# A change to a kernel

A Trainium2 kernel in raw Bass. Each change is traced through the code before it is run; then its result is given, and at the end why.

## The inputs

From the reference program:

~~~python
D_MODEL = 2048
BATCH = 1
SEQ = 512
DEPTH = 2
DEC_BATCH = 8
DEC_SEQ = 1
PAST_LEN = 512
PAGE_SIZE = 128
N_META = 16
NORM_EPS = 1e-6
POOL_WIDTH = D_MODEL // 2
POOL_WINDOWS = (2, 4, 8, 16)
POOL_GROUP = POOL_WIDTH // len(POOL_WINDOWS)
POOL_CTX = max(POOL_WINDOWS) - 1
ATTN_WIDTH = D_MODEL // 2
DA_HEADS = 8
DA_VDIM = ATTN_WIDTH // DA_HEADS
DA_QKDIM = DA_VDIM // 2
DA_SCALE = DA_QKDIM ** -0.5
ROT_DIM = DA_QKDIM // 4
ROPE_THETA = 500000.0
LAMBDA_INIT = 0.8 - 0.6 * math.exp(-0.3 * 0)
Q_BLOCK = 128
EVEN_SPLITS = [POOL_WIDTH, 2 * POOL_WIDTH, 2 * POOL_WIDTH + ATTN_WIDTH,
               2 * POOL_WIDTH + 2 * ATTN_WIDTH, 2 * POOL_WIDTH + 3 * ATTN_WIDTH]
EVEN_IN = 2 * POOL_WIDTH + 4 * ATTN_WIDTH
GLA_HEADS = 4
GLA_KW = D_MODEL // 2
GLA_VW = D_MODEL
GLA_KDIM = GLA_KW // GLA_HEADS
GLA_VDIM = GLA_VW // GLA_HEADS
GLA_RANK = 16
GLA_TAU = 16.0
GLA_CHUNK = 64
ODD_SPLITS = [GLA_KW, 2 * GLA_KW, 2 * GLA_KW + GLA_VW, 2 * GLA_KW + 2 * GLA_VW]
~~~

The reference program's inputs, by name, type and shape:

~~~text
x_prompt: float32 [1, 512, 2048]
x_sample: float32 [8, 1, 2048]
cache_k: float32 [40, 128, 8, 128]
cache_v: float32 [40, 128, 8, 128]
state_pool: float32 [8, 15, 1024]
state_gla: float32 [8, 4, 256, 512]
page_table: int32 [8, 4]
meta_tokens: float32 [16, 2048]
pre_norm_0: float32 [2048]
post_norm_0: float32 [2048]
w_in_0: float32 [2048, 6144]
pool_w_0: float32 [4, 256, 256]
pool_scale_0: float32 [1024]
lambda_q1_0: float32 [64]
lambda_k1_0: float32 [64]
lambda_q2_0: float32 [64]
lambda_k2_0: float32 [64]
subln_0: float32 [128]
w_out_0: float32 [2048, 2048]
pre_norm_1: float32 [2048]
post_norm_1: float32 [2048]
w_in_1: float32 [2048, 6160]
gla_wa2_1: float32 [16, 1024]
gla_ba_1: float32 [1024]
gla_norm_1: float32 [512]
w_out_1: float32 [2048, 2048]
~~~

## The kernel

This version passes the check below. Parts that the changes do not touch are left out, as marked.

~~~python
from contextlib import ExitStack
import numpy as np
import concourse.bass as bass
from concourse import mybir
F32 = mybir.dt.float32
F32R = mybir.dt.float32r
I32 = mybir.dt.int32
ALU = mybir.AluOpType
ACT = mybir.ActivationFunctionType
AX = mybir.AxisListType
P = 128
D = 2048
KT = D // P
HC = KT // 2
META, SEQ, NB = 16, 512, 8
TP = META + SEQ
T = TP + NB
TH = T // 2
TT = 4
TAIL = TP - TT * P
TB = T - TT * P
EPS = 1e-6
NH, PAIRS = 8, 4
# ... lines 24 to 26 left out
CTX = 15
GH, GK, GV, RANK, TAU = 4, 256, 512, 16, 16.0
SUB = 32
PRE0, POST0, PRE1, POST1, PSC, BA, GN, SUBG, SUBG8 = 0, 16, 32, 48, 64, 72, 80, 84, 85
# ... lines 31 to 38 left out
    def __init__(self, sem, phases, by=1):
        self.sem, self.by, self.start, self.names, start = sem, by, {}, {}, 0
# ... lines 41 to 46 left out
    def before(self, phase, name, i=0):
# ... lines 48 to 54 left out
PAIR_TILES = ["qA", "kA", "qB", "kB", "vA", "gA", "vB", "gB", "u0", "u1", "p0", "p1"]
# ... lines 56 to 80 left out
ATTN = [f"{t}A" for t in range(5)] + ["0B", "1B", "s"] + [f"{t}B" for t in range(2, 5)]
SCORES = [x for x in ATTN if x != "s"]
N_OUT0 = len(PAIR_TILES) * PAIRS
# ... lines 84 to 89 stand in the diff
def constants():
    ident = np.eye(P)
    causal = np.where(np.arange(P)[None, :] <= np.arange(P)[:, None], 0.0, -1e30)
    rot = np.zeros((P, P))
    rows = np.arange(P) % 64
    for r in range(P):
        if rows[r] < 8:
            rot[r + 8, r] = -1.0
        elif rows[r] < 16:
            rot[r - 8, r] = 1.0
    pos = np.concatenate([np.arange(TP), np.full(NB, 512)]).astype(np.float64)
    inv = 500000.0 ** (-(np.arange(8) * 2.0) / 16)
    ang = pos[None, :] * inv[rows % 8][:, None]
    on = (rows < 16)[:, None]
    cos, sin = np.where(on, np.cos(ang), 1.0), np.where(on, np.sin(ang), 0.0)
    tail = np.zeros((P, 16 + 16 + 2 + 16 + 2))
    for m in range(2):
        for t in range(TAIL):
            r = TAIL * m + t
            tail[r, t] = 1.0
            tail[r, 16:32] = np.where(np.arange(TAIL) <= t, 0.0, -1e30)
            tail[r, 32 + m] = 1.0
# ... lines 112 to 118 stand in the diff
    lower = (np.arange(P)[:, None] <= np.arange(P)[None, :]).astype(float)
    fold = (np.arange(P)[:, None] % 32 == np.arange(NB)[None, :]).astype(float)
    lower = np.concatenate([lower, fold], 1)
    return [np.ascontiguousarray(a, dtype=np.float32) for a in (both, first, lower)]
def build(nc, A, O, n_both, n_first, n_second):
    y_prompt, y_sample, k_prompt, v_prompt, pool_prompt, gla_prompt, k_sample, v_sample, pool_sample, gla_sample = O
    ctx = ExitStack()
    with ctx:
        def sb(name, shape, dt=F32, where=ctx):
            return where.enter_context(nc.sbuf_tensor(name, shape, dt))
        def sem(name):
            return ctx.enter_context(nc.semaphore(name))
        h_dram = nc.dram_tensor("h_residual", [2, KT, P, T], F32, kind="Internal").ap()
        q_dram = nc.dram_tensor("q_sample_rows", [PAIRS, NB, 2 * P], F32, kind="Internal").ap()
        sn_dram = nc.dram_tensor("new_key_scores", [PAIRS, NB, 4], F32, kind="Internal").ap()
        vs_dram = nc.dram_tensor("v_sample_rows", [GH, NB, GV], F32, kind="Internal").ap()
        xhi = sb("xhi", [P, KT, T], F32R)
        xlo = sb("xlo", [P, KT, T], F32R)
        mix = sb("mix", [P, KT, T])
        wraw = sb("wraw", [P, 2, HC, P])
        whi = sb("whi", [P, 4, HC, P], F32R)
        wlo = sb("wlo", [P, 4, HC, P], F32R)
        both = sb("both", [P, n_both])
        cols = sb("cols", [P, 96])
        rstd = sb("rstd", [P, 2, TH])
# ... lines 144 to 150 stand in the diff
        proj = [ctx.enter_context(nc.psum_tensor(f"proj{i}", [P, 2, 512], F32)) for i in range(2)]
        score = ctx.enter_context(nc.psum_tensor("score", [P, 1024], F32))
        scratch = [ctx.enter_context(nc.psum_tensor(f"scratch{i}", [P, 512], F32)) for i in range(2)]
        banks = [proj[0][:, 0, :], proj[0][:, 1, :], proj[1][:, 0, :], proj[1][:, 1, :],
# ... lines 155 to 157 left out
        s_xin = [sem(f"s_xin{i}") for i in range(5)]
        s_xt = sem("s_xt")
        s_xd, s_xa = sem("s_xd"), sem("s_xa")
# ... lines 161 to 166 stand in the diff
        s_ss, s_rstd = sem("s_ss"), sem("s_rstd")
        s_hst, s_hld = sem("s_hst"), sem("s_hld")
        s_yt, s_hn = sem("s_yt"), sem("s_hn")
# ... lines 170 to 243 left out
        stage = ExitStack()
# ... lines 245 to 247 left out
        stage = ExitStack()
        sb0 = lambda name, shape, dt=F32: sb(name, shape, dt, stage)
        first = sb0("first", [P, n_first])
# ... lines 251 to 287 left out
        stage = ExitStack()
# ... lines 289 to 293 left out
        stage = ExitStack()
# ... lines 295 to 316 left out
        sst = [sb1(f"sst{i}", [P, 2, GV]) for i in range(2)]
        vb = [sb1(f"vb{i}", [P, GV]) for i in range(2)]
        stage.close()
# ... lines 320 to 325 stand in the diff
        def wchunk(w, col, kc, width=P):
            return w[kc * HC * P:(kc + 1) * HC * P, bass.ds(col, width)].rearrange("(k p) n -> p k n", p=P)
        def pair_col(i, g):
# ... lines 329 to 334 left out
        def y_buffer(i):
            i %= 15
            return wraw[:, i // 2, 4 * (i % 2):4 * (i % 2) + 4, :] if i < 4 else ybuf[:, i - 4]
        def pieces(i):
            two = [(scratch[0][:], scratch[1][:]), (proj[1][:, 0, :], proj[1][:, 1, :]),
                   (proj[0][:, 0, :], proj[0][:, 1, :]), (score[:, 0:512], score[:, 512:1024])]
            return two[i % 4]
        block = ctx.enter_context(nc.Block())
        @block.sync
        def _(sp):
# ... lines 345 to 350 stand in the diff
            sp.dma_start(xin[0][0:META, :], mt).then_inc(s_xin[0], 16)
            sp.dma_start(xin[0][META:P, :], xp[0:P - META, :]).then_inc(s_xin[0], 16)
            sp.dma_start(xin[4][0:TAIL, :], xp[SEQ - TAIL:SEQ, :]).then_inc(s_xin[4], 16)
            sp.dma_start(xin[4][TAIL:TB, :], xs).then_inc(s_xin[4], 16)
# ... lines 355 to 360 left out
            sp.wait_ge(s_xa, 6)
            sp.wait_ge(s_tok, 5)
            sp.wait_ge(s_cols, 1)
            sp.dma_start(first[:], A["first"]).then_inc(s_c0, 16)
            sp.dma_start(pages[:], A["page_table"].rearrange("b (o n) -> o (b n)", o=1)).then_inc(s_c0, 16)
            for i, name in enumerate(("lambda_q1_0", "lambda_k1_0", "lambda_q2_0", "lambda_k2_0")):
                sp.dma_start(lam4[:, i, :], A[name].rearrange("(o n) -> o n", o=1).to_broadcast([P, 64])).then_inc(s_c0, 16)
            ck = A["cache_k"].rearrange("n p h e -> n p (h e)")
            cv = A["cache_v"].rearrange("n p h e -> n p (h e)")
            def pair(g, skip=0):
# ... lines 371 to 373 left out
                def fetch(cache, b, ready, src=None):
                    src = src or pages_of(cache, b)
                    sp.wait_ge(*ready)
                    for pg in range(NPG):
                        sp.dma_start(kv[b % KB][:, pg, :], src[pg]).then_inc(s_kv[b % KB], 16)
                def fetch_q(b):
                    sp.dma_start(qb[b % KB][:], q_dram[bass.ds(g, 1), b, :].to_broadcast([P, 2 * P])).then_inc(s_qb[b % KB], 16)
                for c in range(skip, 24):
# ... lines 382 to 400 left out
                    if skip and c == 5:
                        sp.dma_start(h_dram[0].rearrange("k p t -> p k t"), mix[:]).then_inc(s_hst, 16)
                    if c == 13:
                        dst = sn_dram[bass.ds(g, 1)].rearrange("o b c -> (o b) c")
                        sp.wait_ge(s_snr, g + 2)
                        sp.dma_start(dst, small2[TAIL:TB, 0:4]).then_inc(s_sns, 16)
                    if c == 14:
                        src = sn_dram[bass.ds(g, 1)].rearrange("o b (c e) -> (o b c) e", e=1)
                        sp.wait_ge(s_sns, g * 16 + 16)
                        sp.dma_start(small2[0:4 * NB, 40:41], src).then_inc(s_sn, 16)
# ... lines 411 to 421 left out
            def head(s):
                for c in range(24):
                    load(N_HEAD + c // 2 + 12 * s, c % 2, w_in1, head_col(c // 2, s))
                    if c == 2:
                        sp.wait_ge(s_hn, KT)
                        src = A["gla_wa2_1"][:, bass.ds((s + 1) * GK - GK, GK)]
                        sp.wait_ge(*freed_back("head", "G11", s))
                        sp.dma_start(wa2[:], src).then_inc(s_wa2, 16)
# ... lines 430 to 434 left out
            for i in range(20):
# ... lines 436 to 443 left out
                else:
                    sp.dma_start(yp[SEQ - TAIL:SEQ, f], cut(0, TAIL)).then_inc(s_yout[i < 5], 16)
                    sp.dma_start(ys[:, f], cut(TAIL, TB)).then_inc(s_yout[i < 5], 16)
# ... lines 447 to 451 left out
        def _(pool):
            def lo(c, slot, width=P):
                kc = slot % 2
                pool.wait_ge(s_hi, c + 1)
                pool.tensor_tensor(wlo[:, slot, :, 0:width], wraw[:, kc, :, 0:width],
                                   whi[:, slot, :, 0:width].bitcast(F32), ALU.subtract).then_inc(s_lo, 1)
# ... lines 458 to 464 left out
            pool.sem_inc(s_lo, 2)
# ... lines 466 to 472 left out
            def out_proj(r, n0, i, par, last=False, narrow=False):
                n, slot = n0 + 2 * i + par, (2 * (n0 + par) + 2) % 4
# ... lines 475 to 497 left out
            for par in range(2):
                out_proj(3, N_OUT1, 0, par)
            with pool.Fori(1, KT // 2 - 1) as i:
                for par in range(2):
                    out_proj(3, N_OUT1, i, par)
            out_proj(3, N_OUT1, KT // 2 - 1, 0)
            out_proj(3, N_OUT1, KT // 2 - 1, 1, last=True)
        @block.scalar
        def _(act):
            chain = Chain(s_a, act)
            def split(n, kc, par, width=P):
# ... lines 509 to 514 stand in the diff
                act.activation(sq_of[j] if src.shape[1] == T else (tz, te)[j][:], src, ACT.Square).then_inc(s_sq, 1)
            def finish_rms(r):
                act.wait_ge(s_ss, r + 1)
                chain.link(act.activation(rstd[:], score2[:, :, 0:TH], ACT.Ln, scale=1.0 / D, bias=eps))
                act.activation(rstd[:], rstd[:], ACT.Exp, scale=-0.5).then_inc(s_rstd, 1)
            act.preload_act_table_set("natural_log_exp_and_others")
            for name, r, n in (("pre_norm_0", PRE0, 16), ("post_norm_0", POST0, 16), ("pre_norm_1", PRE1, 16),
# ... lines 522 to 525 left out
            act.sem_inc(s_tile, 2)
            act.sem_inc(s_fa, 2)
            for s_credit in (s_kout, s_qk, s_snr, *s_vout, s_uout, exp_done.sem, *s_sout, s_gout):
                act.sem_inc(s_credit, 1)
            squares = [x[:].rearrange("p k t -> p (k t)")[:, a:a + D] for x, a in ((xhi, 0), (xhi, D), (xhi, 2 * D), (xhi, 3 * D), (xlo, 0))]
            for i in range(1, 20, 2):
# ... lines 532 to 536 left out
                if i < 12:
                    act.wait_ge(s_xt, i + 1)
                    act.copy(mix[:, 4 * kq:4 * kq + 4, tt * P:tt * P + w],
                             banks[i % 8].rearrange("p (k t) -> p k t", k=4)[:, :, 0:w]).then_inc(s_xa, 1)
# ... lines 541 to 543 left out
            act.wait_ge(s_xa, 6)
            act.wait_ge(s_cols, 1)
            for k in range(KT):
                act.activation(xhi[:, k, :], mix[:, k, :], ACT.Copy, scale=cols[:, PRE0 + k:PRE0 + k + 1]).then_inc(s_xhi, 1)
# ... lines 548 to 555 left out
            def sigmoid(phase, name, n, i):
                act.wait_ge(s_evac, n + 3)
# ... lines 558 to 560 left out
            def x_hi(stage, a, b):
                for i in range(a, b):
                    k = X_ORDER[stage][i]
                    if i == 0:
                        act.wait_ge(s_tile, (N_OUT0 if stage == "out0" else N_OUT1) + 2)
                        act.wait_ge(*(free_d.at("pair", "PO11", PAIRS - 2) if stage == "out0" else (s_head, GH - 1)))
# ... lines 567 to 574 left out
                    act.activation(xhi[:, k, :], mix[:, k, :], ACT.Copy).then_inc(s_xhi, 1)
            def pair(g, last=False):
                n0 = 12 * g
                def k_rows(hb):
# ... lines 579 to 581 left out
                    act.copy(ktok[:], bank_of("pair", "KT0" + x)[:].rearrange("p (t e) -> p t e", t=TT)).then_inc(s_fa, 1)
# ... lines 583 to 585 left out
                    act.copy(qk_tok[0:TB, :, hb, :], bank_of("pair", "KT1" + x)[0:TB, 0:2 * P].rearrange("p (a e) -> p a e", a=2)).then_inc(s_fa, 1)
# ... lines 587 to 589 left out
                    act.dma_start(k_sample[:, 0, bass.ds(h, 1), :].rearrange("b o e -> b (o e)"), qk_tok[TAIL:TB, 1, hb, :]).then_inc(s_qk, 16)
                    act.dma_start(q_dram[bass.ds(g, 1), :, hb * P:(hb + 1) * P].rearrange("o b e -> (o b) e"), qk_tok[TAIL:TB, 0, hb, :]).then_inc(s_qk, 16)
                def v_rows(hb):
# ... lines 593 to 595 left out
                    act.copy(vtok[hb][:, 0:TT, :], bank_of("pair", "VT0" + x)[:].rearrange("p (t e) -> p t e", t=TT)).then_inc(s_fa, 1)
                    act.wait_ge(*full.at("pair", "VT1" + x, g))
                    act.copy(vtok[hb][0:TB, TT, :], bank_of("pair", "VT1" + x)[0:TB, 0:P]).then_inc(s_fa, 1)
# ... lines 599 to 601 left out
                    act.dma_start(v_sample[:, 0, bass.ds(h, 1), :].rearrange("b o e -> b (o e)"), vtok[hb][TAIL:TB, TT, :]).then_inc(s_vout[hb], 16)
# ... lines 603 to 616 left out
                def o_rstd(hb):
                    x, half = "AB"[hb], TP // 2
                    for a in range(2):
                        act.wait_ge(*full.at("pair", f"SS{a}{x}", g))
                        act.activation(pd[:, a * half:(a + 1) * half], bank_of("pair", f"SS{a}{x}")[:, 0:half], ACT.Ln,
                                       scale=1.0 / P, bias=eps).then_inc(s_fa, 1)
                    act.wait_ge(*free_a.at("pair", f"SS1{x}", g))
# ... lines 624 to 630 stand in the diff
                        act.dma_start(pw[:], A["pool_w_0"][bass.ds(g, 1)].rearrange("o (c p) d -> p (o c) d", p=P)).then_inc(s_pw, 16)
                    if s == 5: k_rows(0)
                    if s == 9: k_rows(1)
# ... lines 634 to 646 left out
                    if s == 21:
                        act.wait_ge(*full.at("pair", "UT", g))
                        act.wait_ge(s_uout, 32 * g + 1)
                        act.copy(utok[0:TB, :], bank_of("pair", "UT")[0:TB, 0:256]).then_inc(s_fa, 1)
                        act.wait_ge(*free_a.at("pair", "UT", g))
                        act.dma_start(pool_prompt[0, :, bass.ds(g * 256, 256)], utok[1:TAIL, :]).then_inc(s_uout, 16)
                        act.dma_start(pool_sample[:, CTX - 1, bass.ds(g * 256, 256)], utok[TAIL:TB, :]).then_inc(s_uout, 16)
# ... lines 654 to 670 left out
                if last:
                    x_hi("out0", 2, 5)
# ... lines 673 to 677 left out
            pair(PAIRS - 1, last=True)
            x_hi("out0", 5, KT)
            for s_out, n in ((s_kout, 32), (s_qk, 96), (s_vout[0], 48), (s_vout[1], 48), (s_uout, 32)):
# ... lines 681 to 691 stand in the diff
                with act.Fori(1, KT // 2 - 1) as i:
                    for par in range(2):
                        out_proj(r, n0, i, par)
                out_proj(r, n0, KT // 2 - 1, 0)
                out_proj(r, n0, KT // 2 - 1, 1, last=not narrow, narrow=narrow)
# ... lines 697 to 699 left out
            out_stage(1, N_OUT0, True)
            split(N_HEAD, 0, 1)
            split(N_HEAD, 1, 1)
            finish_rms(1)
            for k in range(KT):
                act.wait_ge(s_hn, k + 1)
                act.dma_start(h_dram[1, k], mix[:, k, :]).then_inc(s_hst, 16)
                act.activation(xhi[:, k, :], mix[:, k, :], ACT.Copy, scale=cols[:, PRE1 + k:PRE1 + k + 1]).then_inc(s_xhi, 1)
# ... lines 708 to 711 left out
            def head(s, last_head=False):
# ... lines 713 to 734 left out
                def o_rows(c):
                    c0, w = c * P, P if c < TT else TAIL
                    act.wait_ge(*full.at("head", f"OC{c}", s))
                    act.copy(og[:, :, c0:c0 + w], bank_of("head", f"OC{c}")[:, 0:4 * w].rearrange("p (v t) -> p v t", v=4)).then_inc(s_fa, 1)
                def v_rows(j):
                    act.wait_ge(*full.at("head", f"VT0{j}", s))
                    act.copy(gv[:, 0:TT, j * P:(j + 1) * P], bank_of("head", f"VT0{j}")[:].rearrange("p (t e) -> p t e", t=TT)).then_inc(s_fa, 1)
                    act.wait_ge(*full.at("head", f"VT1{j}", s))
                    act.copy(gv[0:TB, TT, j * P:(j + 1) * P], bank_of("head", f"VT1{j}")[0:TB, 0:P]).then_inc(s_fa, 1)
                def fetch_s(b):
# ... lines 745 to 748 left out
                    act.dma_start(vb[i][:], vs_dram[bass.ds(s, 1), b, :].to_broadcast([P, GV])).then_inc(s_vb[i], 16)
# ... lines 750 to 755 left out
                def store_s(b):
                    i = b % 2
                    act.wait_ge(s_snew, 8 * s + b + 1)
# ... lines 759 to 764 stand in the diff
                    if c == 4:
                        act.wait_ge(s_refs, s + 1)
                        act.activation(elast[:], lastr[:], ACT.Exp)
                        act.activation(eg[:], gb[:, :, TP:T], ACT.Exp, scale=1.0 / TAU).then_inc(s_last, 1)
                    if c in (2, 4, 6, 8): v_rows((c - 2) // 2)
                    if c == 9:
                        act.wait_ge(*free_a.at("head", "VT13", s))
                        act.dma_start(vs_dram[bass.ds(s, 1)].rearrange("o b v -> (o b) v"), gv[TAIL:TB, TT, :]).then_inc(s_vs, 16)
# ... lines 773 to 835 left out
            def turned_h(i):
                w = P if i % 5 < TT else TB
# ... lines 838 to 840 left out
                act.copy(y_buffer(i)[0:w], pieces(i)[1][0:w].rearrange("p (k e) -> p k e", k=4)).then_inc(s_hc, 1)
# ... lines 842 to 849 left out
        def _(pe):
            def matmul(out, lhsT, rhs, start=True, stop=True):
# ... lines 852 to 870 stand in the diff
                pe.wait_ge(s_evac, n + 1)
                for i, kt in enumerate(X_ORDER[stage]):
                    kc, k = kt // HC, kt % HC
# ... lines 874 to 887 stand in the diff
                    matmul(score2[:, a, 0:TH], ones, acc[:, a * TH:(a + 1) * TH], stop=False)
                pe.wait_ge(s_sq, KT * r)
                for a in range(2):
                    last = matmul(score2[:, a, 0:TH], ones, te[:, a, :], start=False)
                last.then_inc(s_ss, 1)
                pe.wait_ge(s_ss, r + 1)
                pe.sem_inc(s_acc, 1)
            pe.wait_ge(s_const, 16)
            for i in range(20):
                tt, kq = TILE_ORDER[i // 4], i % 4
                w = P if tt < TT else TB
# ... lines 899 to 904 left out
                if i >= 8:
                    pe.wait_ge((s_xd, s_xa)[i % 2], (i - 8) // 2 + 1)
# ... lines 907 to 914 left out
            def pair(g):
# ... lines 916 to 926 left out
                def run(op):
# ... lines 928 to 950 left out
                    if kind in ("RQ", "RK"):
                        a = int(op[2])
                        pe.wait_ge(s_c0, 96)
                        pe.wait_ge(s_evac, n0 + 2 * hb + (kind == "RK") + 3)
# ... lines 955 to 964 left out
                    elif kind == "VT":
                        pe.wait_ge(s_evac, n0 + 4 + 2 * hb + 3)
# ... lines 967 to 993 left out
                    elif kind == "SS":
                        a, half = int(op[2]), TP // 2
# ... lines 996 to 1003 left out
                    elif op == "UT":
                        pe.wait_ge(s_evac, n0 + 9 + 3)
# ... lines 1006 to 1059 left out
            def out_proj(n0, stage):
                first_tile(n0, n0 % 2, stage)
                for n in range(n0 + 1, n0 + KT):
                    for kc in range(2):
# ... lines 1064 to 1069 stand in the diff
            pe.wait_ge(*free_d.before("head", BY_DVE["head"][0], 0))
            pe.wait_ge(s_lo, 2 * N_LR + 4)
            for k in range(KT):
                pe.wait_ge(s_sq, KT + k + 1)
                for a in range(2):
                    last = matmul(score2[:, a, 0:TH], ones, (tz, te)[k % 2][:, a, :], start=k == 0, stop=k == KT - 1)
                last.then_inc(s_acc, 1)
                pe.wait_ge(s_x, X_SPLIT["in1"] + k + 1)
                w = (k // HC, k % HC)
                for a in range(2):
                    x, out = slice(a * TH, (a + 1) * TH), scratch[a][0:RANK, 0:TH]
                    matmul(out, wlo[:, w[0], w[1], 0:RANK], xhi[:, k, x], start=k == 0, stop=False)
                    matmul(out, whi[:, w[0], w[1], 0:RANK], xlo[:, k, x], start=False, stop=False)
                    lr = matmul(out, whi[:, w[0], w[1], 0:RANK], xhi[:, k, x], start=False, stop=k == KT - 1)
                if k == KT - 1:
                    lr.then_inc(s_tile, 1)
# ... lines 1086 to 1095 stand in the diff
            def head(s):
                n0 = N_HEAD + 12 * s
                def job(name):
# ... lines 1099 to 1107 left out
                def run(op):
# ... lines 1109 to 1125 left out
                    elif kind == "VT":
                        j = int(op[3])
                        pe.wait_ge(s_evac, n0 + j + 3)
# ... lines 1129 to 1201 left out
            for i in range(2):
                if i == 1:
                    pe.wait_ge(s_evac, N_OUT1 + KT + 1)
# ... lines 1205 to 1207 left out
            for i in range(20):
                if i in (2, 15):
                    pe.wait_ge(s_evac, N_OUT1 + KT + 2)
# ... lines 1211 to 1218 left out
                turned(pieces(i)[0], i, mix).then_inc(s_fT, 1)
        @block.vector
        def _(dve):
            chain = Chain(s_vc, dve)
# ... lines 1223 to 1229 stand in the diff
                    dve.scalar_tensor_tensor(out=dst, in0=src, scalar=scale, in1=rstd[:], op0=ALU.mult, op1=ALU.mult).then_inc(s_evac, 1)
                dve.wait_ge(s_evac, n + 3)
            def x_lo(stage, a, b, scale_col=None):
                for i in range(a, b):
                    k = X_ORDER[stage][i]
                    dve.wait_ge(s_xhi, X_SPLIT[stage] + i + 1)
                    if scale_col is None:
                        dve.tensor_tensor(xlo[:, k, :], mix[:, k, :], xhi[:, k, :].bitcast(F32), ALU.subtract).then_inc(s_x, 1)
# ... lines 1238 to 1244 stand in the diff
            dve.sem_inc(s_init, 1)
            for i in list(range(0, 12, 2)) + list(range(12, 20)):
                tt, kq = TILE_ORDER[i // 4], i % 4
                w = P if tt < TT else TB
                dve.wait_ge(s_xt, i + 1)
                dve.tensor_copy(mix[:, 4 * kq:4 * kq + 4, tt * P:tt * P + w],
                                banks[i % 8].rearrange("p (k t) -> p k t", k=4)[:, :, 0:w]).then_inc(s_xd, 1)
                if i == 4:
                    dve.wait_ge(s_v, 1)
                    link(dve.tensor_copy(cols[:, 0:85], banks[7][:, 0:85]))
                    dve.tensor_scalar(cols[:, SUBG8:SUBG8 + 1], cols[:, SUBG:SUBG + 1], 1.0 - LAM_INIT, None, ALU.mult).then_inc(s_cols, 1)
                    dve.wait_ge(s_cols, 1)
            x_lo("in0", 0, 12, PRE0)
# ... lines 1258 to 1260 left out
            dve.wait_ge(s_tok, 6)
            for tt in range(TT + 1):
                w = P if tt < TT else TB
# ... lines 1264 to 1269 stand in the diff
            dve.tensor_copy(rstd[:], score2[:, :, 0:TH]).then_inc(s_rstd, 1)
            dve.memset(qblk[:], 0.0)
            dve.memset(pds[:], 0.0)
            dve.memset(ub[:, :, 0:META], 0.0)
            dve.wait_ge(s_lam, 2)
            link(dve.tensor_tensor(lam[:, 0:1], lam[:, 6:7], lam[:, 7:8], ALU.subtract))
            link(dve.tensor_scalar(lam[:, 1:2], lam[:, 0:1], LAM_INIT, -1.0, ALU.add, ALU.mult))
# ... lines 1277 to 1280 left out
            def pair(g):
                n0 = 12 * g
                os = small[:, 32:48]
                def gate(name, dst):
                    dve.wait_ge(*sigmoid_ready.at("pair", name, g))
                    link(dve.tensor_tensor(dst, tzf, tef, ALU.mult))
                def rope_start(n, dst):
                    evac(n, n % 2, tz[:])
                    link(dve.tensor_tensor(dst[:], tzf, cos, ALU.mult))
                def rope_end(op, x, dst):
                    for a in range(2):
                        c = slice(a * TH, (a + 1) * TH)
                        dve.wait_ge(*full.at("pair", f"{op}{a}{x}", g))
                        dve.tensor_tensor(te[:, a, :], bank_of("pair", f"{op}{a}{x}")[:, 0:TH], sin[:, c], ALU.mult).then_inc(s_fd, 1)
# ... lines 1295 to 1324 left out
                def probs_out(t, hb):
                    x, buf = "AB"[hb], pdT[(5 * hb + t) % 2]
                    dve.wait_ge(*full.at("pair", f"PT{t}{x}", g))
                    src = bank_of("pair", f"PT{t}{x}")
                    if t < TT:
                        dve.tensor_copy(buf[:, 0:(t + 1) * P], src[:, 0:(t + 1) * P]).then_inc(s_fd, 1)
                    else:
                        dve.tensor_copy(buf[:, 0:TT * TAIL], src[:, 0:TT * TAIL])
                        dve.tensor_copy(buf[0:TAIL, TT * TAIL:(TT + 1) * TAIL], src[0:TAIL, TT * TAIL:(TT + 1) * TAIL]).then_inc(s_fd, 1)
# ... lines 1334 to 1352 left out
                def own_key_scores():
# ... lines 1354 to 1356 left out
                    dve.tensor_reduce(small2[0:TB, 0:4], tef[0:TB, 0:2 * P].rearrange("p (m d) -> p m d", d=64), AX.X, ALU.add).then_inc(s_snr, 1)
                def pooled_rows():
                    w = 2 << g
                    dve.wait_ge(*full.at("pair", "SG", g))
                    src = bank_of("pair", "SG")[:, 0:2 * NB * CTX].rearrange("p (b r) -> p b r", r=CTX)
                    dve.tensor_reduce(small[:, 16:32], src[:, :, CTX - (w - 1):CTX], AX.X, ALU.add).then_inc(s_fd, 1)
                def window_means():
                    w = 2 << g
                    dve.wait_ge(*full.at("pair", "UT", g))
                    for j in range(2):
                        u = ub[:, j, 0:META + TP]
                        src, x = u, 1
                        for step in range(g + 1):
                            dst = win[step % 2]
# ... lines 1371 to 1373 left out
                            src, x = dst, 2 * x
# ... lines 1375 to 1409 left out
                def sample_values():
                    dve.wait_ge(*full.at("pair", "W", g))
                    src = bank_of("pair", "W").rearrange("p (i n) -> p i n", i=2)
# ... lines 1413 to 1428 left out
                for s in range(24):
# ... lines 1430 to 1479 left out
                    if s == 22:
                        value_rows(1)
                        gate("p0", mix[:, 2 * g, :])
                        pooled_out(0)
                    if s == 23:
                        last_pair = g == PAIRS - 1
                        if last_pair:
                            x_lo("out0", 0, 2)
                        sample_values()
                        if last_pair:
                            x_lo("out0", 2, 4)
                        mix_head(1)
                        sample_mix()
                        if last_pair:
                            dve.sem_inc(s_mix, 1)
                        gate("p1", mix[:, 2 * g + 1, :])
                        pooled_out(1)
# ... lines 1497 to 1502 stand in the diff
                        k = 2 * i + par
# ... lines 1504 to 1510 stand in the diff
            def add_residual(r, k):
                dve.wait_ge(s_yt, r * KT + k + 1)
                dve.wait_ge(s_hld, 16 * r + 16)
                dve.tensor_tensor(mix[:, k, :], mix[:, k, :], hbuf[:, k, :], ALU.add).then_inc(s_hn, 1)
            out_stage(1, N_OUT0, POST0)
            dve.wait_ge(s_rstd, 2)
            dve.sem_inc(s_evac, 1)
            for k in range(KT + 2):
                if k < KT:
                    scaled(0, k)
                if 1 <= k <= KT:
# ... lines 1522 to 1527 stand in the diff
            dve.wait_ge(s_tile, N_LR + 3)
            for a in range(2):
                dve.tensor_tensor(lrT[:, a * TH:(a + 1) * TH], scratch[a][0:RANK, 0:TH], rstd[0:RANK, a, :], ALU.mult).then_inc(s_lr, 1)
            dve.wait_ge(s_c1, 16)
            dve.wait_ge(s_hst, 16 + 16 * KT)
            def head(s, last_head=False):
                n0 = N_HEAD + 12 * s
                def two(buf, j):
                    return buf[:, j, :].rearrange("p (a t) -> p a t", a=2)
                def gate(v):
                    dve.wait_ge(*sigmoid_ready.at("head", f"g{v}", s))
                    link(dve.tensor_tensor(tile_at(mix, 4 * s + v), tzf, tef, ALU.mult))
                def decay_logits(j):
# ... lines 1541 to 1545 left out
                    dve.sem_inc(s_zg, 1)
# ... lines 1547 to 1564 left out
                def distances(c):
# ... lines 1566 to 1569 left out
                    else:
                        x = gb[:, :, TT * P:TP]
                        dve.tensor_tensor(eq[:, :, 0:TAIL], x, x[:, :, 7:8].to_broadcast([P, 2, TAIL]), ALU.subtract).then_inc(dq_ready.sem, 1)
# ... lines 1573 to 1586 left out
                def masked(c):
                    w = P if c < TT else TAIL
                    src = bank_of("head", f"SK{c}")
# ... lines 1590 to 1594 left out
                    dve.tensor_copy(kd[0:w, :], src[0:w, P:3 * P]).then_inc(s_fd, 1)
                def update(c):
                    for j in range(2):
                        dve.wait_ge(*full.at("head", f"SU{c}{j}", s))
                        src = bank_of("head", f"SU{c}{j}")
                        if c == 0:
                            dve.tensor_copy(state[:, j, :], src[:]).then_inc(s_fd, 1)
# ... lines 1602 to 1612 left out
                for c in range(24):
                    tile, done_tile = c // 2, c % 2 == 1
                    kind = HEAD_TILES[tile]
                    if done_tile:
                        par = (1 + tile) % 2
# ... lines 1618 to 1677 left out
                for v in range(4):
                    link(dve.scalar_tensor_tensor(out=og[:, v, :], in0=og[:, v, :], scalar=cols[:, GN + v:GN + v + 1], in1=r, op0=ALU.mult, op1=ALU.mult))
                    m = tile_at(mix, 4 * s + v)
                    last = dve.tensor_tensor(m, m, og[:, v, :], ALU.mult)
                    if v < 3:
                        link(last)
                        if last_head:
                            dve.sem_inc(s_mix, 1)
                            x_lo("out1", 7 + v, 8 + v)
# ... lines 1687 to 1689 left out
                chain.enter(s, HEAD_LINKS)
                head(s)
                chain.leave(GH - 1)
# ... lines 1693 to 1698 stand in the diff
            for i in range(20):
                tt = i % 5
                w = P if tt < TT else TB
# ... lines 1702 to 1727 left out
~~~

## The check

Each version is built for the chip and then run in the instruction-level simulator with its race detector on. The run must end, and the outputs must be finite and agree with the reference within bounds. A version can fail by a data race, a semaphore race, a deadlock, NaN or inf, wrong values, a read of memory that it has not written, or a refusal by the build. The simulator fills memory that was never written with NaN and refuses most reads of bytes that still belong to an earlier tile. The race detector takes semaphore waits and drains, with what follows from them, as order. Queue order serves between TensorE's matmuls and transposes, except in the row-tile case below; on another engine it does not order a compute instruction's write after an earlier compute instruction's read, whatever the distance. It also counts as data races, when nothing orders them, two engines on one PSUM bank and 32-partition quadrant, reads included; two matmuls from different row tiles of one tiling mode into one bank and quadrant; and two Pool instructions in which different Q7 cores both read or both write the same 16 partitions, the cores being counted from each operand's start partition. A wait on an engine's compute instruction covers its earlier compute instructions. Most reads of SBUF or PSUM bytes last written under another tensor's name are refused, padding included.

## Change 1, to the kernel above

~~~diff
--- before.py
+++ after.py
@@ -84,6 +84,11 @@
 N_LR = N_OUT0 + KT
 N_HEAD = N_LR + 1
 N_OUT1 = N_HEAD + len(HEAD_TILES) * GH
+FIRST_TILES = (0, N_OUT0, N_OUT1)
+def tail_count(n):
+    return n + 1 if isinstance(n, int) and n < N_LR else n
+def raw_halves_after(n):
+    return 1 + (4 if n + 1 == N_LR else 2 if n + 1 in FIRST_TILES else 0)
 X_SPLIT = {"in0": 0, "out0": KT, "in1": 2 * KT, "out1": 3 * KT}
 X_ORDER = {"in0": list(range(KT)), "out0": [0, 1, 2, 3, 4, 5, 8, 9, 10, 11, 12, 13, 6, 14, 15, 7],
            "in1": list(range(KT)), "out1": list(range(KT))}
@@ -112,7 +117,8 @@
     for r in range(4 * NB):
         tail[r, 34 + r // 2] = 1.0
         tail[r, 50 + r % 2] = 1.0
-    both = np.concatenate([ident, np.ones((P, P))], 1)
+    stack = (np.arange(P)[:, None] % 32 == np.arange(TB)[None, :]).astype(float)
+    both = np.concatenate([ident, np.ones((P, P)), stack], 1)
     first = np.concatenate([causal, rot, cos, sin, tail], 1)
     count = np.stack([1.0 / np.minimum(w, np.arange(16) + 1) for w in (2, 4, 8, 16)]).reshape(1, 64)
     first = np.concatenate([first, np.repeat(count, P, 0)], 1)
@@ -144,7 +150,9 @@
         tz = sb("tz", [P, 2, TH])
         te = sb("te", [P, 2, TH])
         stat = sb("stat", [P, 32])
-        ident, ones = both[:, 0:P], both[:, P:2 * P]
+        xtail = sb("xtail", [P, KT, TB])
+        parts = sb("parts", [P, P])
+        ident, ones, stack = both[:, 0:P], both[:, P:2 * P], both[:, 2 * P:2 * P + TB]
         tzf = tz[:].rearrange("p a t -> p (a t)")
         tef = te[:].rearrange("p a t -> p (a t)")
         rstdf = rstd[:].rearrange("p a t -> p (a t)")
@@ -161,6 +169,8 @@
         s_raw = [sem("s_raw0"), sem("s_raw1")]
         s_hi, s_lo = sem("s_hi"), sem("s_lo")
         s_tile = sem("s_tile")
+        s_xtail, s_rawread = sem("s_xtail"), sem("s_rawread")
+        s_parts, s_pcopy = sem("s_parts"), sem("s_pcopy")
         s_evac = sem("s_evac")
         s_xhi, s_x = sem("s_xhi"), sem("s_x")
         s_sq, s_acc = sem("s_sq"), sem("s_acc")
@@ -320,6 +330,10 @@
         w_in0, w_out0, w_in1, w_out1 = A["w_in_0"], A["w_out_0"], A["w_in_1"], A["w_out_1"]
         eps, one = stat[:, 0:1], stat[:, 1:2]
         score2 = score[:].rearrange("p (b n) -> p b n", b=2)
+        def tile_out(par):
+            return proj[par][:].rearrange("p b n -> p (b n)")[:, 0:T].rearrange("p (a t) -> p a t", a=2)
+        def parts_of(par):
+            return proj[par][:, 1, P:2 * P]
         sq_of = [tzf, tef]
         def tile_at(buf, i, a=0, b=T):
             return buf[:, bass.ds(i, 1), a:b].rearrange("p o t -> p (o t)")
@@ -345,6 +359,7 @@
             def load(n, kc, w, col, width=P):
                 src = wchunk(w, col, kc, width)
                 sp.wait_ge(s_lo, 2 * n + kc + 1)
+                sp.wait_ge(s_rawread, 2 * n + kc + 1)
                 sp.dma_start(wraw[:, kc, :, 0:width], src).then_inc(s_raw[kc], 16)
             xp, xs, mt = A["x_prompt"][0], A["x_sample"].rearrange("b s d -> (b s) d"), A["meta_tokens"]
             sp.dma_start(both[:], A["both"]).then_inc(s_const, 16)
@@ -509,6 +524,9 @@
                 act.wait_ge(s_raw[kc], n * 16 + 16)
                 act.wait_ge(s_tile, n + 1)
                 act.activation(whi[:, 2 * par + kc, :, 0:width], wraw[:, kc, :, 0:width], ACT.Copy).then_inc(s_hi, 1)
+            def copy_parts(count, par):
+                act.wait_ge(s_parts, count)
+                act.copy(parts[:], parts_of(par)).then_inc(s_pcopy, 1)
             def square(r, j, k, src, ready=None):
                 if not (isinstance(k, int) and r == 1 and k < 2):
                     act.wait_ge(s_acc, (r - 1) * KT + k - 1)
@@ -624,7 +642,11 @@
                     act.activation(pd[:, 0:TP], pd[:, 0:TP], ACT.Exp, scale=-0.5).then_inc(ro_ready.sem, 1)
                 for s in range(24):
                     tile = (s + 2) // 2
+                    if s % 2 == 0 and s:
+                        copy_parts(n0 + s // 2 + 1, (s // 2) % 2)
                     split(n0 + tile, s % 2, tile % 2)
+                    if s == 0:
+                        copy_parts(n0 + 1, 0)
                     if s == 3:
                         act.wait_ge(*free_d.before("pair", BY_DVE["pair"][0], g))
                         act.dma_start(spool[:], A["state_pool"][:, :, bass.ds(g * 256, 256)].rearrange("b r c -> (b r) c")).then_inc(s_sg, 16)
@@ -681,11 +703,16 @@
                 act.wait_ge(s_out, n * PAIRS + 1)
             def out_proj(r, n0, i, par, last=False, narrow=False):
                 n = n0 + 2 * i + par
+                first = par == 0 and isinstance(i, int) and i == 0
+                if not first:
+                    copy_parts(n0 - (n0 > N_LR) + 2 * i + par + 1, (n0 + par) % 2)
                 if not last:
                     for kc in range(2):
                         split(n + 1, kc, (n0 + par + 1) % 2, RANK if narrow else P)
+                if first:
+                    copy_parts(n0 - (n0 > N_LR) + 1, n0 % 2)
                 act.wait_ge(s_tile, n + 3)
-                square(r, par, 2 * i + par, proj[(n0 + par) % 2][:, :, 0:TH])
+                square(r, par, 2 * i + par, tile_out((n0 + par) % 2))
             def out_stage(r, n0, narrow):
                 for par in range(2):
                     out_proj(r, n0, 0, par)
@@ -759,6 +786,8 @@
                     act.dma_start(gla_sample[b, bass.ds(s, 1)].rearrange("o (j p) v -> p (o j) v", p=P), sst[i][:]).then_inc(s_sout[i], 16)
                 for c in range(24):
                     tile = (c + 2) // 2
+                    if c % 2 == 0:
+                        copy_parts(n0 + c // 2, (1 + c // 2) % 2)
                     split(n0 + tile, c % 2, (tile + 1) % 2)
                     if c == 2: decay_logs(0)
                     if c == 3: decay_logs(1)
@@ -852,19 +881,47 @@
                 return pe.matmul(out, lhsT, rhs, start=start, stop=stop, skip_group_check=True)
             def transpose(out, x):
                 return pe.transpose(out, x, ident[0:x.shape[0], 0:x.shape[0]])
+            MAIN = slice(0, TT * P)
+            def products(out, slot, k, kt, x, start, stop):
+                matmul(out, wlo[:, slot, k, :], xhi[:, kt, x], start=start, stop=False)
+                matmul(out, whi[:, slot, k, :], xlo[:, kt, x], start=False, stop=False)
+                return matmul(out, whi[:, slot, k, :], xhi[:, kt, x], start=False, stop=stop)
+            def tail_parts(par, kc, weights, start=True, stop=True):
+                for k in range(HC):
+                    kt, j = kc * HC + k, k % 4
+                    last = matmul(parts_of(par)[32 * j:32 * j + TB, :], xtail[:, kt, :], weights[:, k, :],
+                                  start=start and kt < 4, stop=stop and kt >= KT - 4)
+                return last
+            def tail_from_raw(n, par):
+                for kc in range(2):
+                    pe.wait_ge(s_raw[kc], n * 16 + 16)
+                    last = tail_parts(par, kc, wraw[:, kc])
+                    if kc == 0:
+                        last.then_inc(s_rawread, 1)
+                last.then_inc(s_rawread, raw_halves_after(n))
+                pe.wait_ge(s_rawread, 2 * n + 3 + raw_halves_after(n))
+                pe.sem_inc(s_parts, 1)
+            def tail_sum(n, par):
+                pe.wait_ge(s_pcopy, tail_count(n) if n < N_LR else n)
+                return matmul(proj[par][:, 1, 0:TB], parts[:], stack)
             def chunk(n, par, kc):
                 if kc == 0:
                     pe.wait_ge(s_evac, n + 1)
+                else:
+                    tail_sum(n, par)
+                    if n + 1 not in FIRST_TILES and n + 1 != N_LR:
+                        tail_from_raw(n + 1, 1 - par)
                 pe.wait_ge(s_lo, 2 * n + kc + 3)
-                slot = 2 * par + kc
-                for a in range(2):
-                    for k in range(HC):
-                        x = slice(a * TH, (a + 1) * TH)
-                        kt = kc * HC + k
-                        out = proj[par][:, a, 0:TH]
-                        matmul(out, wlo[:, slot, k, :], xhi[:, kt, x], start=kt == 0, stop=False)
-                        matmul(out, whi[:, slot, k, :], xlo[:, kt, x], start=False, stop=False)
-                        last = matmul(out, whi[:, slot, k, :], xhi[:, kt, x], start=False, stop=kt == KT - 1)
+                for k in range(HC):
+                    kt = kc * HC + k
+                    last = products(proj[par][:, 0, :], 2 * par + kc, k, kt, MAIN, kt == 0, kt == KT - 1)
+                    if kc == 0 and k == 1:
+                        if n - 1 in FIRST_TILES:
+                            tail_sum(n - 1, 1 - par).then_inc(s_tile, 1)
+                        if n - 1 in FIRST_TILES or n - 1 == N_HEAD:
+                            if n - 1 == N_HEAD:
+                                pe.wait_ge(s_xtail, 3)
+                            tail_from_raw(n, par)
                 if kc == 1:
                     last.then_inc(s_tile, 1)
             def first_tile(n, par, stage):
@@ -874,14 +931,12 @@
                     if k == 0:
                         pe.wait_ge(s_lo, 2 * n + kc + 3)
                     pe.wait_ge(s_x, X_SPLIT[stage] + i + 1)
-                    slot = 2 * par + kc
-                    for a in range(2):
-                        x = slice(a * TH, (a + 1) * TH)
-                        out = proj[par][:, a, 0:TH]
-                        matmul(out, wlo[:, slot, k, :], xhi[:, kt, x], start=i == 0, stop=False)
-                        matmul(out, whi[:, slot, k, :], xlo[:, kt, x], start=False, stop=False)
-                        last = matmul(out, whi[:, slot, k, :], xhi[:, kt, x], start=False, stop=i == KT - 1)
-                last.then_inc(s_tile, 1)
+                    products(proj[par][:, 0, :], 2 * par + kc, k, kt, MAIN, i == 0, i == KT - 1)
+                pe.wait_ge(s_xtail, {"in0": 1, "out0": 2, "out1": 4}[stage])
+                for half, weights in enumerate((whi, wlo)):
+                    for kc in range(2):
+                        last = tail_parts(par, kc, weights[:, 2 * par + kc].bitcast(F32), half == 0, half == 1)
+                last.then_inc(s_parts, 1)
             def sum_squares(r):
                 pe.wait_ge(s_acc, KT * r - 1)
                 for a in range(2):
@@ -1064,6 +1119,7 @@
                         chunk(n, n % 2, kc)
             out_proj(N_OUT0, "out0")
             sum_squares(1)
+            pe.sem_inc(s_parts, 1)
             pe.wait_ge(s_rstd, 2)
             pe.wait_ge(s_evac, N_HEAD + 1)
             pe.wait_ge(*free_a.before("head", BY_ACT["head"][0], 0))
@@ -1086,10 +1142,8 @@
                 if w[1] == 0:
                     pe.wait_ge(s_lo, 2 * N_HEAD + w[0] + 3)
                 for a in range(2):
-                    x, out = slice(a * TH, (a + 1) * TH), proj[1][:, a, 0:TH]
-                    matmul(out, wlo[:, 2 + w[0], w[1], :], xhi[:, k, x], start=k == 0, stop=False)
-                    matmul(out, whi[:, 2 + w[0], w[1], :], xlo[:, k, x], start=False, stop=False)
-                    last = matmul(out, whi[:, 2 + w[0], w[1], :], xhi[:, k, x], start=False, stop=k == KT - 1)
+                    x, out = ((MAIN, proj[1][:, 0, :]), (slice(TT * P, T), proj[1][:, 1, 0:TB]))[a]
+                    last = products(out, 2 + w[0], w[1], k, x, k == 0, k == KT - 1)
             last.then_inc(s_tile, 1)
             pe.wait_ge(s_acc, 2 * KT)
             pe.sem_inc(s_ss, 1)
@@ -1223,7 +1277,7 @@
             link = chain.link
             def evac(n, par, dst, scale=None):
                 dve.wait_ge(s_tile, n + 3)
-                src = proj[par][:, :, 0:TH]
+                src = tile_out(par)
                 if scale is None:
                     dve.tensor_tensor(dst, src, rstd[:], ALU.mult).then_inc(s_evac, 1)
                 else:
@@ -1238,7 +1292,14 @@
                     else:
                         dve.scalar_tensor_tensor(out=xlo[:, k, :], in0=mix[:, k, :], scalar=cols[:, scale_col + k:scale_col + k + 1],
                                                  in1=xhi[:, k, :].bitcast(F32), op0=ALU.mult, op1=ALU.subtract).then_inc(s_x, 1)
+            def x_tail(gain=None):
+                src = mix[:, :, TT * P:T]
+                if gain is None:
+                    dve.tensor_copy(xtail[:], src).then_inc(s_xtail, 1)
+                else:
+                    dve.tensor_tensor(xtail[:], src, cols[:, gain:gain + KT][:, :, None].to_broadcast([P, KT, TB]), ALU.mult).then_inc(s_xtail, 1)
             dve.sem_inc(s_evac, 2)
+            dve.sem_inc(s_rawread, 4)
             dve.sem_inc(s_fd, 2)
             dve.memset(stat[:, 1:], 1.0)
             link(dve.memset(stat[:, 0:1], EPS))
@@ -1264,6 +1325,10 @@
                 last = dve.tensor_scalar(tzf[:, tt * P:tt * P + w], ident[:, 0:w], stat[:, 8 + tt:9 + tt], None, ALU.mult)
             last.then_inc(s_diag, 1)
             x_lo("in0", 12, KT, PRE0)
+            dve.wait_ge(s_xa, 6)
+            dve.memset(parts_of(0), 0.0)
+            dve.memset(parts_of(1), 0.0)
+            x_tail(PRE0)
             dve.tensor_copy(maskr[:, 0, :], ident)
             dve.tensor_copy(maskr[:, 1, :], causal).then_inc(s_maskr, 1)
             dve.wait_ge(s_ss, 1)
@@ -1497,6 +1562,7 @@
             for g in range(PAIRS):
                 pair(g)
             x_lo("out0", 4, KT)
+            x_tail()
             def out_stage(r, n0, post):
                 with dve.Fori(0, KT // 2) as i:
                     for par in range(2):
@@ -1504,7 +1570,7 @@
                         dst = tile_at(mix, k).rearrange("p (a t) -> p a t", a=2)
                         gain = cols[:, bass.ds(2 * i + (post + par), 1)]
                         dve.wait_ge(s_sq, 2 * i + ((r - 1) * KT + par + 1))
-                        dve.tensor_scalar(dst, proj[(n0 + par) % 2][:, :, 0:TH], gain, None, ALU.mult).then_inc(s_evac, 1)
+                        dve.tensor_scalar(dst, tile_out((n0 + par) % 2), gain, None, ALU.mult).then_inc(s_evac, 1)
                 dve.wait_ge(s_evac, n0 + KT + 2)
             def scaled(r, k):
                 dve.tensor_tensor(mix[:, k, :], mix[:, k, :], rstdf, ALU.mult).then_inc(s_yt, 1)
@@ -1522,6 +1588,7 @@
                     add_residual(0, k - 1)
                 if k >= 2:
                     x_lo("in1", k - 2, k - 1, PRE1)
+            x_tail(PRE1)
             dve.wait_ge(s_rstd, 3)
             dve.memset(st[:], 0.0)
             link(dve.memset(qd[:], 0.0))
@@ -1693,6 +1760,7 @@
             head(GH - 1, last_head=True)
             dve.sem_inc(s_mix, 1)
             x_lo("out1", 10, KT)
+            x_tail()
             dve.memset(score[:, 0:5], 0.0).then_inc(s_zero, 1)
             out_stage(3, N_OUT1, POST1)
             dve.wait_ge(s_rstd, 4)
~~~

### Trace

1. The diff, hunk by hunk.
 - FIRST_TILES = (0, 48, 113), `tail_count` and `raw_halves_after` are added. N_LR is 64 and N_HEAD is 65.
 - `both` gains `stack`, 24 columns. SBUF gains `xtail` [128,16,24] and `parts` [128,128].
 - s_xtail, s_rawread, s_parts and s_pcopy are new.
 - `tile_out(par)` is flat columns 0:536 of proj[par]: all of bank 0 and columns 0:24 of bank 1. `parts_of(par)` is bank 1, columns 128:256.
 - SP `load` also waits on s_rawread.
 - ACT gains `copy_parts` in pair, out_proj and head, and its square reads `tile_out`.
 - PE gains `products`, `tail_parts`, `tail_from_raw` and `tail_sum`. `chunk`, `first_tile` and the in1 loop are rewritten, and a `sem_inc(s_parts, 1)` follows sum_squares(1).
 - DVE evacuates `tile_out`, clears both parts regions and writes `xtail` four times.

2. Shapes. T = 536 = 512 + 24. A main product writes 512 fp32 columns, exactly one bank. `tail_parts` writes partitions 32j to 32j+23, columns 128:256 of bank 1, with k-tiles j, j+4, j+8 and j+12 accumulating in quadrant j. The transposed result is token by weight column. `tail_sum` multiplies `parts` by `stack`, giving weight column by token at columns 0:24. The operands xtail, wraw and the bitcast whi/wlo are all fp32. `both` is loaded by one DMA of width n_both, so the constant and tile grow together. Growth is about 2.1 KiB per partition; the total cannot be formed from the printed lines.

3. Do start flags destroy a live sum? The Trainium skill's PSUM page says a first matmul clears bits, not data, over the bank in each quadrant written. In `tail_parts` the start is at kt < 4, one per quadrant, before that quadrant's later adds. `tail_sum(n)` clears bits only after the parts of n are finished. Main products are in bank 0. Nothing is lost.

4. Is `parts_of` readable in rows 24 to 31 of each quadrant? `tail_parts` never names them. DVE's `memset(parts_of(0), 0.0)` and its twin write them before `x_tail(PRE0)` raises s_xtail to 1, and first_tile waits on that value. `stack` does have ones for residues 0 to 23 only, so those rows contribute zero.

5. Do the s_rawread counts fit? It starts at 4. Loads 0 and 1 need 1 to 4. tail_from_raw(1) gives 5, then 6, and its wait is 2*1+3+1 = 6. For n = 47 the last increment is 3, reaching 100, which load 49 needs. For n = 63 it is 5, reaching 134, which load(66, 1) needs. tail_from_raw(66) then ends at 136. These agree.

6. Does s_parts match s_pcopy? Tiles 0 to 63 give 64 in both. The extra sem_inc makes s_parts 65. Head c = 0 copies with count 65, and tile 66 copies with count 66, matching `tail_sum(66)` waiting for 66. `parts` itself is single: tail_sum(n) precedes tail_from_raw(n+1) on PE, whose s_rawread wait precedes s_parts, so copy n+1 cannot overwrite early. At a first tile, tail_sum(0) runs inside chunk(1,0) before tail_from_raw(1). No cycle shows there.

7. Is xtail overwritten too early? The raw tail of tile 47 is read in chunk 46; `x_tail()` for out0 follows DVE's evacuation of tile 47. PE's later s_tile covers the read. Closed.

8. Who holds bank 1 of proj[1-par] when `tail_from_raw(n + 1, 1 - par)` writes it? Take out0, n = 49, par = 1. PE waited `s_evac` >= 50 at kc = 0. With the initial 2, tile 47 is the one that raises it to 50; tile 48 raises it to 51. Tile 48 sits in proj[0], and DVE reads it with `tensor_scalar(dst, tile_out(...))`, bank 1 columns 0:24 included. At kc = 1 PE calls tail_sum(49), then tail_from_raw(50, 0), which writes proj[0] bank 1.

9. Could another wait imply s_evac >= 51? tail_sum(49) waits s_pcopy >= 50. ACT issues square(48) before that copy, so the square's read is covered, but DVE's tensor_scalar waits for s_sq and runs after the square, beside the copy. s_raw for tile 50 comes from `load`, whose waits are s_lo >= 101 or 102 and s_rawread. `lo` waits on s_hi; `split` waits on s_raw and s_tile. None passes through tile 48's s_evac. Some of Pool's out_proj lines are left out; no printed line there waits on s_evac. The PE loop itself has only chunks between. The old code wrote proj[1-par] only in the next chunk, after `s_evac` >= n + 2. The new write precedes that wait.

10. A middle trip, n = 55: wait 56 covers tile 53, while tile 54 is in the bank written for tile 56. It is the same gap. In pairs, n = 1: tail_from_raw(2, 0) needs s_evac 3, and the kc = 0 wait asks 2. Left-out `run` operations may cover some tiles. For the last tile of a stage, n + 1 in FIRST_TILES or N_LR skips the call.

11. The extra sem_inc: ACT's head copy reads proj[1] bank 1, columns 128:256, once s_parts is 65. PE raises it before the in1 loop, which writes proj[1] bank 1, columns 0:24, through its last k. split(66), whose s_tile wait is only for 67, comes after the copy, and tile 65's completion is 68. Different columns do not help: the skill's PSUM page has any two engines on one bank and quadrant collide. ACT lines 708 to 711 are left out, so this one is less settled than step 8.

12. Weighing: arithmetic, counts and accumulation hold up. The early tail write into the other buffer's bank 1 is unordered with DVE's evacuation of the previous tile, and the detector judges by semaphores rather than elapsed time. The head copy is a second gap of the same kind. The expected first failure is a PSUM data race between PE and DVE.

Verdict before the run: it fails with a data race (chance of passing: 13 in 100).

### Result

The version failed with a data race.

~~~text
PsumBankConflict: PSUM bank conflict (core 0): PE WRITE(proj0) and the earlier DVE READ(proj0) both use PSUM bank 1, partitions 0-31, and nothing orders them: the earlier instruction is DVE instruction #821 and engine PE is only synchronized with DVE instructions through #820.
Prior Instruction I-19430 : DVE TensorScalarPtr out=[dt.float32@mix_set:R[DVE_tmp_19428][[8576, 128], [1, 536]]] in=[dt.float32@proj0_set:[[1024, 128], [1, 536]], dt.float32@cols_set:R[DVE_tmp_19435][[96, 128], [1, 1]]] op0=AluOpType.mult reverse0=False op1=AluOpType.bypass reverse1=False apply_transpose=False is_tensor_scalar_addr=False is_scalar_tensor_tensor=False is_tensor_tensor_scan=False negate_second_output=False  update:S[s_evac]++1
Current Instruction I-10552 :  PE Matmult wait:S[s_raw0]>=816 out=[dt.float32@proj0_set+640:[[1024, 24], [1, 128]]] in=[dt.float32@wraw_set:[[2048, 128], [1, 128]], dt.float32@xtail_set:[[384, 128], [1, 24]]] start_tensor_calc=True stop_tensor_calc=False tile_size=(128, 32) tile_position=(0, 0) 
~~~

## Why change 1 failed

Another version passed the same check. Against the failing version (the hunks that bear on the fault; 5 others are left out):

~~~diff
--- before.py
+++ after.py
@@ -786,9 +787,9 @@
                     act.dma_start(gla_sample[b, bass.ds(s, 1)].rearrange("o (j p) v -> p (o j) v", p=P), sst[i][:]).then_inc(s_sout[i], 16)
                 for c in range(24):
                     tile = (c + 2) // 2
-                    if c % 2 == 0:
-                        copy_parts(n0 + c // 2, (1 + c // 2) % 2)
                     split(n0 + tile, c % 2, (tile + 1) % 2)
+                    if c % 2 and not (last_head and c == 23):
+                        copy_parts(n0 + tile - 1, (tile + 1) % 2)
                     if c == 2: decay_logs(0)
                     if c == 3: decay_logs(1)
                     if c == 4:
@@ -902,14 +903,15 @@
                 pe.wait_ge(s_rawread, 2 * n + 3 + raw_halves_after(n))
                 pe.sem_inc(s_parts, 1)
             def tail_sum(n, par):
-                pe.wait_ge(s_pcopy, tail_count(n) if n < N_LR else n)
+                pe.wait_ge(s_pcopy, tail_count(n))
                 return matmul(proj[par][:, 1, 0:TB], parts[:], stack)
             def chunk(n, par, kc):
                 if kc == 0:
                     pe.wait_ge(s_evac, n + 1)
                 else:
+                    pe.wait_ge(s_evac, n + 2)
                     tail_sum(n, par)
-                    if n + 1 not in FIRST_TILES and n + 1 != N_LR:
+                    if n + 1 not in FIRST_TILES + (N_LR, N_OUT1 + KT):
                         tail_from_raw(n + 1, 1 - par)
                 pe.wait_ge(s_lo, 2 * n + kc + 3)
                 for k in range(HC):
@@ -1119,7 +1121,6 @@
                         chunk(n, n % 2, kc)
             out_proj(N_OUT0, "out0")
             sum_squares(1)
-            pe.sem_inc(s_parts, 1)
             pe.wait_ge(s_rstd, 2)
             pe.wait_ge(s_evac, N_HEAD + 1)
             pe.wait_ge(*free_a.before("head", BY_ACT["head"][0], 0))
~~~

In the Matmult, `s_raw0` >= 816 is 50*16+16, so this is `tail_from_raw(50, 0)`, called by `chunk(49, 1, 1)`. Its output offset 640 is column 128 of bank 1 of proj0. The DVE instruction is the out0 `tensor_scalar` of tile 48, reading `tile_out(0)`, whose columns 512 to 535 lie in the same bank.

PE had only waited `s_evac` >= 50. The counter starts at 2, so tile 47 makes it 50 and tile 48 makes it 51. The copy that `tail_sum(49)` waits for follows ACT's square of tile 48, but not DVE's read. The original kernel wrote a tile's buffer only after its own `pe.wait_ge(s_evac, n + 1)`, which for tile 50 means 51. The change writes it one tile earlier.

The repair adds `pe.wait_ge(s_evac, n + 2)` before `tail_sum(n, par)` and the early tail. For n = 49 that is 51, which is the missing order, so this is a cure.

The deciding rule comes from the message and from the skill's PSUM page: two engines may not use one bank and quadrant at once, whatever the columns. By that page a chip that overlaps them raises `PSUM_COLLISION` and the reader mostly gets wrong data, so a chip would be harmed (not run).

The trace in hindsight. Step 8 decided it, naming the very pair: tile 50's early tail against DVE's read of tile 48. Step 9 rightly found no other wait, though Pool lines were left out.

Step 10 is false in "For the last tile of a stage, n + 1 in FIRST_TILES or N_LR skips the call": at n = 128, n + 1 is 129, which is in neither (0, 48, 113) nor 64. So `tail_from_raw(129, 1)` runs and waits for `s_raw` >= 2080. No printed load serves it, so a later hang is likely (not run). The passing version excludes `N_OUT1 + KT`.

Step 11's second gap was not reported. The passing version lacks it: the extra `pe.sem_inc(s_parts, 1)` and the head's copy at c = 0 are gone. It rested partly on left-out ACT lines.

To carry over. When a change makes PE write part of the next tile into the other PSUM buffer ahead of time, recount the evacuation semaphore at the new write for each bank it touches, and evaluate every skip condition at the very last tile.
